# A change to a kernel

A Trainium2 kernel in Tile. Each change is traced through the code before it is run; then its result is given, and at the end why.

## The inputs

From the reference program:

~~~python
D_MODEL = 1024
BATCH = 1
SEQ = 512
DEPTH = 2
CHUNK = 64
Q_BLOCK = 128
N_A_LAYERS = DEPTH // 2
N_B_LAYERS = DEPTH - N_A_LAYERS
A_HEADS = 8
A_HEAD_DIM = D_MODEL // (2 * A_HEADS)
B_HEADS = 16
B_HEAD_DIM = D_MODEL // B_HEADS
LEFT_CHUNKS = 8
BAND_CHUNKS = LEFT_CHUNKS + 1
MAX_REL_DIST = 256
D_FF = -(-8 * D_MODEL // (3 * 256)) * 256
ROPE_THETA = 10000.0
LN_EPS = 1e-5
SUBLN_EPS = 1e-5
DEEPNORM_ALPHA = (2 * DEPTH) ** 0.25
DEEPNORM_BETA = (8 * DEPTH) ** -0.25
kernel_name = "yoco_diffattn_chunkband_deepnorm"
_drawn_inputs = setup_inputs
def setup_inputs(seed: int = 0) -> dict:
    key = jax.random.key(seed)
    ks = jax.random.split(key, 14)
    f32 = jnp.float32
    d = D_MODEL
    nrm = lambda k, shape, sc: jax.random.normal(k, shape, f32) * sc
    return {
        "x": nrm(ks[0], (BATCH, SEQ, d), 1.0),
        "a_w_qkv": nrm(ks[1], (N_A_LAYERS, d, 3 * d), d ** -0.5),
        "a_lambda": nrm(ks[2], (N_A_LAYERS, 4, A_HEAD_DIM), 0.1),
        "a_subln_g": 1.0 + nrm(ks[3], (N_A_LAYERS, 2 * A_HEAD_DIM), 0.02),
        "a_w_o": nrm(ks[4], (N_A_LAYERS, d, d), d ** -0.5 * DEEPNORM_BETA),
        "kv_w": nrm(ks[5], (d, 2 * d), d ** -0.5),
        "b_w_q": nrm(ks[6], (N_B_LAYERS, d, d), d ** -0.5),
        "b_rel_bias": nrm(ks[7], (N_B_LAYERS, B_HEADS, 2 * MAX_REL_DIST + 1), 0.2),
        "b_w_o": nrm(ks[8], (N_B_LAYERS, d, d), d ** -0.5 * DEEPNORM_BETA),
        "ln_g": 1.0 + nrm(ks[9], (DEPTH, 2, d), 0.02),
        "ln_b": nrm(ks[10], (DEPTH, 2, d), 0.02),
        "ffn_w_in": nrm(ks[11], (DEPTH, d, 2 * D_FF), d ** -0.5),
        "ffn_w_out": nrm(ks[12], (DEPTH, D_FF, d), D_FF ** -0.5 * DEEPNORM_BETA),
    }
def setup_inputs(seed=0):
    import zlib
    import numpy as np
    out = dict(_drawn_inputs(seed))
    spreads = {}
    factors = {'a_subln_g': 22.816, 'b_rel_bias': 7.216}
    for name, (base, spread) in spreads.items():
        noise = np.random.default_rng([zlib.crc32(name.encode()), seed]).standard_normal(out[name].shape)
        drawn = base * np.exp(spread * noise) if base else spread * noise
        out[name] = __import__('jax').numpy.asarray(drawn.astype(out[name].dtype))
    for name, factor in factors.items():
        out[name] = (out[name] * factor).astype(out[name].dtype)
    return out
~~~

## The kernel

This version passes the check below.

~~~python
import math
from contextlib import ExitStack
import numpy as np
import concourse.bass as bass
import concourse.tile as tile
from concourse import mybir
from concourse._compat import with_exitstack
from concourse.masks import make_identity
F32 = mybir.dt.float32
F32R = mybir.dt.float32r
BF16 = mybir.dt.bfloat16
AF = mybir.ActivationFunctionType
ALU = mybir.AluOpType
AX = mybir.AxisListType
P = 128
S = 512
D = 1024
NT = S // P
KT = D // P
HA = 8
HB = 16
DFF = 2816
NF = DFF // P
HALF = 512
ALPHA = 4 ** 0.25
LN_EPS = 1e-5
SUBLN_EPS = 1e-5
LAMBDA_INIT = 0.8 - 0.6 * math.exp(-0.3 * 0)
SCALE = 64 ** -0.5
NEG = -(2.0 ** 100)
EXT = 640
NRAW = 3
ET = mybir.EngineType
MANUAL = {ET.PE, ET.Activation, ET.DVE, ET.Pool, ET.SP}
NSPL = 4
AHEAD = 2
HELD = 6
FA = ((1000.0, 1500.0, 300.0), (700.0, 1200.0, 100.0), 26, (1000.0, 1800.0, 1500.0))
FB = ((1300.0, 1600.0, 1000.0), (1300.0, 1600.0, 1000.0), 26, (1300.0, 1600.0, 1000.0))
@with_exitstack
def trunk(ctx, tc, x, a_w_qkv, a_lambda, a_subln_g, a_w_o, kv_w, b_w_q, b_rel_bias, b_w_o,
          ln_g, ln_b, ffn_w_in, ffn_w_out, cos_t, sin_t, out):
    nc = tc.nc
    PS = bass.MemoryType.PSUM
    const = ctx.enter_context(tc.tile_pool(name="const", bufs=1))
    small = ctx.enter_context(tc.tile_pool(name="small", bufs=4))
    resid = ctx.enter_context(tc.tile_pool(name="resid", bufs=4))
    lnp = ctx.enter_context(tc.tile_pool(name="lnp", bufs=1))
    wraw = ctx.enter_context(tc.tile_pool(name="wraw", bufs=NRAW))
    wspl = ctx.enter_context(tc.tile_pool(name="wspl", bufs=NSPL))
    psp = ctx.enter_context(tc.tile_pool(name="psp", bufs=2, space=PS))
    dram = ctx.enter_context(tc.tile_pool(name="dram", bufs=1, space=bass.MemoryType.DRAM))
    def bank(tag, name):
        return psp.tile([P, HALF], F32, tag=tag, name=name)
    def pair(name):
        return psp.tile([P, 2, HALF], F32, tag="sc", name=name)
    clk = [0.0]
    pending = []
    def mm(out_, lhsT, rhs, start, stop, cost=1.0):
        nc.tensor.matmul(out_, lhsT, rhs, start=start, stop=stop)
        clk[0] += cost * (out_.free_size() / 2.4 + 3)
    def transpose(out_, in_):
        nc.tensor.transpose(out_, in_, ident)
        clk[0] += 109
    def later(ns, fn):
        pending.append((clk[0] + ns, len(pending), fn))
    def tick(everything=False):
        while pending:
            first_ = min(pending, key=lambda p_: p_[0])
            if first_[0] > clk[0] and not everything:
                break
            pending.remove(first_)
            first_[2]()
    def now(gen):
        for _ in gen:
            tick()
    def weave(main, fill):
        credit = 0.0
        def more():
            at = clk[0]
            if next(fill, None) is None:
                return None
            tick()
            return clk[0] - at
        for want in main:
            if callable(want):
                while not want():
                    credit += more()
                continue
            tick()
            credit -= want
            while credit < 0:
                got = more()
                if not got:
                    credit = 0.0
                    break
                credit += got
        now(fill)
    ident = const.tile([P, P], F32, name="ident")
    make_identity(nc, ident)
    mexp = const.tile([P, 1], F32, name="mexp")
    nc.gpsimd.memset(mexp, -0.5)
    ind = const.tile([1, P], BF16, name="ind")
    nc.vector.memset(ind[:, 0:64], 1.0)
    nc.vector.memset(ind[:, 64:P], 0.0)
    negrow = const.tile([1, 64], BF16, name="negrow")
    nc.vector.memset(negrow, NEG)
    xTh = const.tile([P, KT, S], F32R, name="xTh")
    xTl = const.tile([P, KT, S], F32R, name="xTl")
    plan, order = {}, []
    def chunk(key, w, k0, nk, c0, n, pool=False):
        order.append(key)
        plan[key] = (w.rearrange("(k p) n -> p k n", p=P)[:, k0:k0 + nk, c0:c0 + n], [nk, n], pool)
    def plan_cols(key, w, c0, pool=False):
        chunk(key, w, 0, KT, c0, P, pool)
    def plan_out(name, w, nk, held):
        for h in range(2):
            for c in range(nk // 2):
                chunk(f"{name}_{h}_{c}", w, 2 * c, 2, h * HALF, HALF, h == 1 and c >= (nk - held) // 2)
    def plan_ffn(l):
        for f in range(NF):
            plan_cols(f"g{l}_{f}", ffn_w_in[l], f * P, f < 2)
            plan_cols(f"u{l}_{f}", ffn_w_in[l], DFF + f * P, f < 2)
        plan_out(f"fo{l}", ffn_w_out[l], NF, HELD)
    def plan_values(name, w, c0, g, pool=False):
        for c in range(2):
            chunk(f"{name}_{g}_{c}", w, 4 * c, 4, c0 + g * 256, 256, pool)
    w_qkv = a_w_qkv[0]
    def plan_qk_a(h):
        plan_cols(f"q{h}", w_qkv, h * P)
        plan_cols(f"k{h}", w_qkv, D + h * P, h > 1)
    def plan_qk_b(p):
        plan_cols(f"bq{p}", b_w_q[0], p * P, p == 0)
        plan_cols(f"bk{p}", kv_w, p * P, p == 0)
    FILL_A = [("qk", 2), ("qk", 3), ("v", 2), ("qk", 4), ("qk", 5), ("v", 3), ("qk", 6), ("qk", 7)]
    FILL_B = [("qk", 2), ("qk", 3), ("v", 2), ("qk", 4), ("qk", 5), ("v", 3), ("qk", 6), ("qk", 7)]
    plan_values("va", w_qkv, 2 * D, 0)
    plan_qk_a(0)
    plan_values("va", w_qkv, 2 * D, 1)
    plan_qk_a(1)
    for kind, i in FILL_A:
        plan_qk_a(i) if kind == "qk" else plan_values("va", w_qkv, 2 * D, i, True)
    plan_out("oa", a_w_o[0], KT, KT)
    plan_ffn(0)
    plan_qk_b(0)
    plan_values("vb", kv_w, D, 0)
    plan_qk_b(1)
    plan_values("vb", kv_w, D, 1)
    for kind, i in FILL_B:
        plan_qk_b(i) if kind == "qk" else plan_values("vb", kv_w, D, i, True)
    plan_out("ob", b_w_o[0], KT, KT)
    plan_ffn(1)
    raws, splits = {}, {}
    state = {"raw": 0, "split": 0, "live": 0, "taken": 0}
    def fetch():
        i = state["raw"]
        if i < len(order):
            src, shape, _ = plan[order[i]]
            raws[i] = wraw.tile([P] + shape, F32, tag="raw", name=f"raw_{order[i]}")
            nc.sync.dma_start(raws[i], src)
            state["raw"] += 1
    def advance():
        while state["live"] < NSPL and state["split"] < min(len(order), state["taken"] + AHEAD):
            i = state["split"]
            key = order[i]
            _, shape, pool = plan[key]
            raw = raws.pop(i)
            hi = wspl.tile([P] + shape, F32R, tag="hi", name=f"hi_{key}")
            nc.scalar.copy(hi, raw)
            lo = wspl.tile([P] + shape, F32R, tag="lo", name=f"lo_{key}")
            (nc.gpsimd if pool else nc.vector).tensor_sub(lo, raw, hi.bitcast(F32))
            splits[key] = (hi, lo)
            state["split"] += 1
            state["live"] += 1
            fetch()
    def take(key):
        assert order[state["taken"]] == key, (order[state["taken"]], key)
        state["taken"] += 1
        advance()
        return splits[key]
    def free(key):
        del splits[key]
        state["live"] -= 1
        advance()
    def feature_major(ps, w, lo=0, hi=S):
        wh, wl = w
        n = 0
        for kt in range(KT):
            for w_, x_ in ((wh, xTh), (wh, xTl), (wl, xTh)):
                mm(ps, w_[:, kt, :], x_[:, kt, lo:hi], start=(n == 0), stop=(n == 3 * KT - 1))
                n += 1
            yield True
    def token_major(ps, sh, sl, wh, wl, first, last):
        for i, (s_, w_) in enumerate(((sh, wh), (sh, wl), (sl, wh))):
            mm(ps, s_, w_, start=(first and i == 0), stop=(last and i == 2))
    def transpose_split(src, t):
        for g in range(2):
            pt = bank("sm", f"xt_ps_{t}_{g}")
            for j in range(4):
                transpose(pt[:, j * P:(j + 1) * P], src[:, (4 * g + j) * P:(4 * g + j + 1) * P])
            pv = pt.rearrange("p (j q) -> p j q", j=4)
            dh = xTh[:, 4 * g:4 * g + 4, t * P:(t + 1) * P]
            dl = xTl[:, 4 * g:4 * g + 4, t * P:(t + 1) * P]
            nc.scalar.copy(dh, pv)
            nc.vector.tensor_sub(dl, pv, dh.bitcast(F32))
    def ln_params(l, i):
        g = lnp.tile([P, D], F32, tag="g", name=f"ln_g_{l}_{i}")
        b = lnp.tile([P, D], F32, tag="b", name=f"ln_b_{l}_{i}")
        nc.sync.dma_start(g, ln_g[l, i:i + 1, :].broadcast_to([P, D]))
        nc.sync.dma_start(b, ln_b[l, i:i + 1, :].broadcast_to([P, D]))
        return g, b
    def residual(y, ps, h, st):
        ys = y[:, h * HALF:(h + 1) * HALF]
        nc.vector.scalar_tensor_tensor(ys, ys, ALPHA, ps, op0=ALU.mult, op1=ALU.add)
        nc.vector.bn_stats(st[:, h, :], ys)
    def layer_norm(y, st, g, b, name, done_=None):
        mv = small.tile([P, 2], F32, tag="mv", name=f"mv_{name}")
        nc.vector.bn_aggr(mv, st)
        rs = small.tile([P, 1], F32, tag="rs", name=f"rs_{name}")
        nc.gpsimd.tensor_scalar_add(rs, mv[:, 1:2], LN_EPS)
        nc.gpsimd.tensor_tensor(rs, rs, mexp, op=ALU.pow)
        for h in range(2):
            sl = slice(h * HALF, (h + 1) * HALF)
            nc.vector.scalar_tensor_tensor(y[:, sl], y[:, sl], mv[:, 0:1], g[:, sl],
                                           op0=ALU.subtract, op1=ALU.mult)
        for h in range(2):
            sl = slice(h * HALF, (h + 1) * HALF)
            nc.vector.scalar_tensor_tensor(y[:, sl], y[:, sl], rs, b[:, sl], op0=ALU.mult, op1=ALU.add)
            if done_:
                done_(sl)
    def project_out(sth, stl, nk, get_xres, banks0, lead, held, gate, ln, tr, name):
        def step(b, t, k, w_, j):
            ts_ = slice(t * P, (t + 1) * P)
            token_major(b, sth(k)[:, ts_], stl(k)[:, ts_], w_[0][:, j, :], w_[1][:, j, :], k == 0, k == nk - 1)
            return True
        b01 = banks0(0)
        ws = []
        for c in range(lead // 2):
            while not gate(2 * c + 1):
                yield True
            ws.append(take(f"{name}_0_{c}"))
            for j in range(2):
                for t in range(2):
                    yield step(b01[t], t, 2 * c + j, ws[c], j)
        while not gate(-1):
            yield True
        b23 = banks0(1)
        for c in range(lead // 2):
            for j in range(2):
                for t in range(2):
                    yield step(b23[t], 2 + t, 2 * c + j, ws[c], j)
            free(f"{name}_0_{c}")
        xres = get_xres()
        for c in range(lead // 2, nk // 2):
            while not gate(2 * c + 1):
                yield True
            w_ = take(f"{name}_0_{c}")
            for j in range(2):
                for t in range(NT):
                    yield step((b01 + b23)[t], t, 2 * c + j, w_, j)
            free(f"{name}_0_{c}")
        sts = []
        for t in range(NT):
            sts.append(small.tile([P, 2, 6], F32, tag="st", name=f"st_{name}_{t}"))
        for t in (2, 3, 0, 1) if lead else range(NT):
            residual(xres[t], (b01 + b23)[t], 0, sts[t])
        pa, pb = pair(f"{name}_1a"), pair(f"{name}_1b")
        banks = [pa[:, 0, :], pa[:, 1, :], pb[:, 0, :], pb[:, 1, :]]
        split = (nk - held) // 2
        for c in range(split):
            w_ = take(f"{name}_1_{c}")
            for j in range(2):
                for t in range(NT):
                    yield step(banks[t], t, 2 * c + j, w_, j)
            free(f"{name}_1_{c}")
        ws = []
        for t in range(NT):
            for i in range(held // 2):
                if t == 0:
                    ws.append(take(f"{name}_1_{split + i}"))
                for j in range(2):
                    yield step(banks[t], t, 2 * (split + i) + j, ws[i], j)
                if t == NT - 1:
                    free(f"{name}_1_{split + i}")
            residual(xres[t], banks[t], 1, sts[t])
            ln(t, xres[t], sts[t])
            if tr and t in (1, 2):
                tr(t - 1, xres[t - 1])
    def swiglu(l, xres, pre, ln, tr):
        with tc.tile_pool(name=f"hp{l}", bufs=1, reuse_waits="tile") as hp, \
                tc.tile_pool(name=f"fp{l}", bufs=2, reuse_waits="tile") as fp:
            hs = [hp.tile([P, 2, S], F32R, name=f"h_{l}_{f}") for f in range(NF)]
            def gate_up(f, gu, w, lo, hi, last):
                n = hi - lo
                for i, nm in enumerate("gu"):
                    now(feature_major(gu[:, i, lo:hi], w[i], lo, hi))
                    if last:
                        free(f"{nm}{l}_{f}")
                sg = fp.tile([P, S], F32, tag="sg", name=f"sg_{l}_{f}_{lo}")
                nc.scalar.activation(sg[:, :n], gu[:, 0, lo:hi], AF.Silu)
                nc.vector.tensor_mul(sg[:, :n], sg[:, :n], gu[:, 1, lo:hi])
                h = hs[f]
                nc.scalar.copy(h[:, 0, lo:hi], sg[:, :n])
                nc.vector.tensor_sub(h[:, 1, lo:hi], sg[:, :n], h[:, 0, lo:hi].bitcast(F32))
            def weights(f):
                return take(f"g{l}_{f}"), take(f"u{l}_{f}")
            pre[0]()
            pairs = [(pair(f"gu_{l}_{f}"), weights(f)) for f in range(2)]
            for f in range(2):
                gate_up(f, *pairs[f], 0, S // 2, False)
            pre[1]()
            for f in range(2):
                gate_up(f, *pairs[f], S // 2, S, True)
            for f in range(2, NF):
                gate_up(f, pair(f"gu_{l}_{f}"), weights(f), 0, S, True)
            def banks0(i):
                return [bank(("sm", "pj")[i], f"f{l}_0_{i}{j}") for j in range(2)]
            now(project_out(lambda k: hs[k][:, 0, :], lambda k: hs[k][:, 1, :], NF, lambda: xres,
                            banks0, 0, HELD, lambda k: True, ln, tr, f"fo{l}"))
    values_done = [0]
    def value_quarter(g, banks, name):
        ws = [take(f"{name}_{g}_{c}") for c in range(2)]
        def part(i):
            for t in (2 * i, 2 * i + 1):
                b = banks[i][:, (t % 2) * 256:(t % 2) * 256 + 256]
                for k in range(KT):
                    ts_ = slice(t * P, (t + 1) * P)
                    w_ = ws[k // 4]
                    token_major(b, xTh[:, k, ts_], xTl[:, k, ts_], w_[0][:, k % 4, :], w_[1][:, k % 4, :],
                                k == 0, k == KT - 1)
                    if t == NT - 1 and k % 4 == 3:
                        free(f"{name}_{g}_{k // 4}")
                    yield True
                nc.scalar.copy(vt[t][:, g * 256:(g + 1) * 256], b)
            if i:
                values_done[0] = g + 1
        return part(0), part(1)
    def value_fill(g, name):
        banks = [bank("pj", f"{name}_ps{i}_{g}") for i in range(2)]
        for p_ in value_quarter(g, banks, name):
            yield from p_
    def scores(sc, q, k, qt):
        kend = (qt + 1) * P
        N = max(kend, 256)
        qs = slice(qt * P, (qt + 1) * P)
        for i, (a, b) in enumerate(((0, 0), (0, 1), (1, 0))):
            for m in range(2):
                ms = slice(m * 64, (m + 1) * 64)
                mm(sc[:, m, :N], q[a][ms, qs], k[b][ms, :N], start=(i == 0), stop=False)
        for m in range(2):
            mm(sc[:, m, kend - 64:kend], ind, negrow, start=False, stop=True)
    xin = []
    for t in range(NT):
        xt = resid.tile([P, D], F32, tag="res", name=f"xin_{t}")
        nc.sync.dma_start(xt, x[0, t * P:(t + 1) * P, :])
        xin.append(xt)
        if t < 2:
            fetch()
    while state["raw"] < NRAW:
        fetch()
    phase = ExitStack()
    oTp = phase.enter_context(tc.tile_pool(name="oTa", bufs=1))
    ap1 = phase.enter_context(tc.tile_pool(name="ap1", bufs=1))
    ap2 = phase.enter_context(tc.tile_pool(name="ap2", bufs=2))
    oTh = oTp.tile([P, KT, S], F32R, name="oTh")
    oTl = oTp.tile([P, KT, S], F32R, name="oTl")
    cosb = ap1.tile([P, S], F32, name="cosb")
    sinb = ap1.tile([P, S], F32, name="sinb")
    nc.sync.dma_start(cosb, cos_t)
    nc.sync.dma_start(sinb, sin_t)
    lam_in = ap1.tile([P, 4, 64], F32, name="lam_in")
    nc.sync.dma_start(lam_in.rearrange("p a b -> p (a b)"),
                      a_lambda.rearrange("o a b -> o (a b)").broadcast_to([P, 256]))
    gsub = ap1.tile([P, P], F32, name="gsub")
    nc.sync.dma_start(gsub, a_subln_g[0:1, :].broadcast_to([P, P]))
    qk = {}
    def qk_a(h):
        res = {}
        def rope(nm, scale, ps):
            r = ap2.tile([P, S], F32, tag="r", name=f"{nm}r_{h}")
            nc.scalar.copy(r, ps)
            sw = ap2.tile([P, S], F32, tag="sw", name=f"{nm}sw_{h}")
            for b in range(4):
                nc.sync.dma_start(sw[b * 32:(b + 1) * 32, :], r[(b ^ 1) * 32:((b ^ 1) + 1) * 32, :])
            rc = ap2.tile([P, S], F32, tag="rc", name=f"{nm}rc_{h}")
            nc.vector.tensor_mul(rc, r, cosb)
            def turn():
                nc.gpsimd.tensor_mul(sw, sw, sinb)
            def add():
                nc.vector.tensor_add(rc, rc, sw)
                hi = ap2.tile([P, S], F32R, tag=nm + "h", name=f"{nm}h_{h}")
                nc.scalar.activation(hi, rc, AF.Copy, scale=scale)
                res[nm + "h"] = hi
            def low():
                hi = res[nm + "h"]
                lo = ap2.tile([P, S], F32R, tag=nm + "l", name=f"{nm}l_{h}")
                nc.vector.scalar_tensor_tensor(lo, rc, scale, hi.bitcast(F32), op0=ALU.mult, op1=ALU.subtract)
                res[nm] = (hi, lo)
                if "q" in res and "k" in res:
                    qk[h] = (res["q"], res["k"])
            later(3500, turn)
            later(5200, add)
            later(6200, low)
        for nm, scale in (("q", SCALE), ("k", 1.0)):
            w = take(f"{nm}{h}")
            ps = bank("pj", f"{nm}_ps_{h}")
            yield from feature_major(ps, w)
            free(f"{nm}{h}")
            rope(nm, scale, ps)
    va, vb = pair("va_ps0"), pair("va_ps1")
    vbank = [va[:, 0, 0:256], va[:, 1, 0:256], vb[:, 0, 0:256], vb[:, 1, 0:256]]
    def first_values(t, c, w_):
        ts_ = slice(t * P, (t + 1) * P)
        for j in range(4):
            k = 4 * c + j
            token_major(vbank[t], xTh[:, k, ts_], xTl[:, k, ts_], w_[0][:, j, :], w_[1][:, j, :],
                        k == 0, k == KT - 1)
    transpose_split(xin[0], 0)
    w0 = take("va_0_0")
    transpose_split(xin[1], 1)
    first_values(0, 0, w0)
    first_values(1, 0, w0)
    w1 = take("va_0_1")
    transpose_split(xin[2], 2)
    first_values(0, 1, w1)
    first_values(1, 1, w1)
    transpose_split(xin[3], 3)
    for t in (2, 3):
        for c, w_ in ((0, w0), (1, w1)):
            first_values(t, c, w_)
    free("va_0_0")
    free("va_0_1")
    vt = []
    for t in range(NT):
        vt.append(resid.tile([P, D], F32, tag="res", name=f"va_{t}"))
    for t in range(NT):
        nc.scalar.copy(vt[t][:, 0:256], vbank[t])
    values_done[0] = 1
    now(qk_a(0))
    now(value_fill(1, "va"))
    lam_m = ap1.tile([P, 2, 64], F32, name="lam_m")
    nc.vector.tensor_mul(lam_m, lam_in[:, 0:4:2, :], lam_in[:, 1:4:2, :])
    lam_s = ap1.tile([P, 2], F32, name="lam_s")
    nc.vector.tensor_reduce(lam_s, lam_m, axis=AX.X, op=ALU.add)
    lam_e = ap1.tile([P, 2], F32, name="lam_e")
    nc.scalar.activation(lam_e, lam_s, AF.Exp)
    nlam = ap1.tile([P, 1], F32, name="nlam")
    nc.vector.tensor_sub(nlam, lam_e[:, 1:2], lam_e[:, 0:1])
    nc.vector.tensor_scalar_add(nlam, nlam, -LAMBDA_INIT)
    nc.vector.tensor_scalar_mul(gsub, gsub, 1.0 - LAMBDA_INIT)
    now(qk_a(1))
    def unit_a(h, qt):
        kend = (qt + 1) * P
        n_ = f"{h}_{qt}"
        q, k = qk[h]
        sc = pair(f"sc_{n_}")
        scores(sc, q, k, qt)
        nm = small.tile([P, 2], F32, tag="nm", name=f"nm_{n_}")
        nc.vector.tensor_reduce(nm, sc[:, :, :kend], axis=AX.X, op=ALU.max, negate=True)
        e = ap2.tile([P, 2, HALF], F32, tag="e", name=f"e_{n_}")
        s = small.tile([P, 2], F32, tag="s", name=f"s_{n_}")
        for m in range(2):
            nc.scalar.activation(e[:, m, :kend], sc[:, m, :kend], AF.Exp, bias=nm[:, m:m + 1],
                                 accum_out=s[:, m:m + 1])
        yield
        r = small.tile([P, 2], F32, tag="r", name=f"r_{n_}")
        nc.vector.reciprocal(r, s)
        c = small.tile([P, 1], F32, tag="c", name=f"c_{n_}")
        nc.vector.scalar_tensor_tensor(c, s[:, 0:1], r[:, 1:2], nlam, op0=ALU.mult, op1=ALU.mult)
        nc.vector.scalar_tensor_tensor(e[:, 0, :kend], e[:, 1, :kend], c, e[:, 0, :kend],
                                       op0=ALU.mult, op1=ALU.add)
        yield
        pt = bank("sm", f"at_{n_}")
        for kt in range(qt + 1):
            transpose(pt[:, kt * P:(kt + 1) * P], e[:, 0, kt * P:(kt + 1) * P])
        aT = ap2.tile([P, HALF], F32, tag="aT", name=f"aT_{n_}")
        nc.scalar.copy(aT[:, :kend], pt[:, :kend])
        yield
        for kt in range(qt + 1):
            mm(pt[:, 0:P], aT[:, kt * P:(kt + 1) * P], vt[kt][:, h * P:(h + 1) * P],
               start=(kt == 0), stop=(kt == qt), cost=4.0)
        sq = ap2.tile([P, P], F32, tag="sq", name=f"sq_{n_}")
        ms = small.tile([P, 1], F32, tag="ms", name=f"ms_{n_}")
        nc.scalar.activation(sq, pt[:, 0:P], AF.Square, scale=r[:, 0:1], accum_out=ms)
        nc.gpsimd.tensor_scalar(ms, ms, 1.0 / P, SUBLN_EPS, op0=ALU.mult, op1=ALU.add)
        rr = small.tile([P, 1], F32, tag="rr", name=f"rr_{n_}")
        nc.gpsimd.tensor_tensor(rr, ms, mexp, op=ALU.pow)
        nc.gpsimd.tensor_tensor(rr, rr, r[:, 0:1], op=ALU.mult)
        yield
        nc.vector.scalar_tensor_tensor(sq, pt[:, 0:P], rr, gsub, op0=ALU.mult, op1=ALU.mult)
        yield
        transpose(pt[:, P:2 * P], sq)
        oh = oTh[:, h, qt * P:(qt + 1) * P]
        nc.scalar.copy(oh, pt[:, P:2 * P])
        nc.vector.tensor_sub(oTl[:, h, qt * P:(qt + 1) * P], pt[:, P:2 * P], oh.bitcast(F32))
        yield
    done = {"o": -1, "s": False}
    def attention_a():
        units = [(h, qt) for h in range(HA) for qt in range(NT)]
        live = {}
        nu = len(units)
        for i in range(nu + 2):
            fs = FA[0] if i < FA[2] else FA[1] if i < nu else FA[3]
            if i < nu:
                h = units[i][0]
                yield lambda: h in qk and 2 * values_done[0] > h
                live[i] = unit_a(*units[i])
                next(live[i])
                done["s"] = i == nu - 1
                yield fs[0]
            if i >= 2:
                next(live[i - 2])
                next(live.pop(i - 2))
                done["o"] = units[i - 2][0] - (units[i - 2][1] < NT - 1)
            if 0 <= i - 1 < nu:
                next(live[i - 1])
                if i < nu:
                    next(live[i])
                yield fs[1]
                next(live[i - 1])
                yield fs[2]
            elif i < nu:
                next(live[i])
    def fill(lst, qkf, name, oproj):
        for kind, i in lst:
            yield from (qkf(i) if kind == "qk" else value_fill(i, name))
        yield from oproj
    def o_proj(oh, ol, res_src, l, name):
        def get_xres():
            del xres[:]
            for t in range(NT):
                xt = resid.tile([P, D], F32, tag="res", name=f"{name}_x_{t}")
                nc.sync.dma_start(xt, res_src(t))
                xres.append(xt)
            lng.append(ln_params(l, 0))
            return xres
        def banks0(i):
            if i == 0:
                return [bank("pj", f"{name}_0_{j}") for j in range(2)]
            pa = pair(f"{name}_0_23")
            return [pa[:, 0, :], pa[:, 1, :]]
        def gate(k):
            return done["s"] if k < 0 else done["o"] >= k
        yield from project_out(
            lambda k: oh[:, k, :], lambda k: ol[:, k, :], KT, get_xres, banks0, 6, 8, gate,
            lambda t, xr, st: layer_norm(xr, st, *lng[-1], f"{l}0_{t}"),
            lambda t, xr: transpose_split(xr, t), name)
    xres, lng = [], []
    extd = dram.tile([HB, EXT], F32, name="extd")
    skew = dram.tile([HB, P, EXT], F32, name="skew")
    tab = ap1.tile([HB, 513], F32, name="tab")
    nc.sync.dma_start(tab, b_rel_bias[0])
    nc.sync.dma_start(extd[:, 255:EXT], tab[:, 0:EXT - 255])
    lead = ap1.tile([HB, 255], F32, name="lead")
    nc.vector.tensor_copy(lead, tab[:, 0:1].broadcast_to([HB, 255]))
    nc.sync.dma_start(extd[:, 0:255], lead)
    weave(attention_a(), fill(FILL_A, qk_a, "va", o_proj(oTh, oTl, lambda t: x[0, t * P:(t + 1) * P, :], 0, "oa")))
    tick(True)
    phase.close()
    lng.append(ln_params(0, 1))
    x2d = dram.tile([S, D], F32, name="x2d")
    for h in range(HB):
        nc.gpsimd.dma_start(skew[h], extd[h:h + 1, :].broadcast_to([P, EXT]))
    def ln_01(t, xr, st):
        layer_norm(xr, st, *lng[-1], f"01_{t}")
        nc.sync.dma_start(x2d[t * P:(t + 1) * P, :], xr)
    def pre(xr):
        return [lambda: transpose_split(xr[2], 2), lambda: transpose_split(xr[3], 3)]
    swiglu(0, xres, pre(xres), ln_01, lambda t, xr: transpose_split(xr, t))
    phase = ExitStack()
    oTp = phase.enter_context(tc.tile_pool(name="oTb", bufs=1, reuse_waits="tile"))
    bp1 = phase.enter_context(tc.tile_pool(name="bp1", bufs=1, reuse_waits="tile"))
    bp2 = phase.enter_context(tc.tile_pool(name="bp2", bufs=2, reuse_waits="tile"))
    oTh = oTp.tile([P, KT, S], F32R, name="oTh1")
    oTl = oTp.tile([P, KT, S], F32R, name="oTl1")
    def qk_b(p):
        parts = [("bq", SCALE), ("bk", 1.0)]
        res = []
        def split_(nm, scale, ps):
            hi = bp2.tile([P, S], F32R, tag=nm + "h", name=f"{nm}h_{p}")
            lo = bp2.tile([P, S], F32R, tag=nm + "l", name=f"{nm}l_{p}")
            nc.scalar.activation(hi, ps, AF.Copy, scale=scale)
            nc.vector.scalar_tensor_tensor(lo, ps, scale, hi.bitcast(F32), op0=ALU.mult, op1=ALU.subtract)
            res.append((hi, lo))
        if p == 0:
            ws = [take(f"{nm}{p}") for nm, _ in parts]
            pss = [bank("pj", f"{nm}_ps_{p}") for nm, _ in parts]
            for lo in (0, S // 2):
                for w, ps, (nm, _) in zip(ws, pss, parts):
                    now(feature_major(ps[:, lo:lo + S // 2], w, lo, lo + S // 2))
                    if lo:
                        free(f"{nm}{p}")
                yield True
            for (nm, scale), ps in zip(parts, pss):
                split_(nm, scale, ps)
        else:
            for nm, scale in parts:
                w = take(f"{nm}{p}")
                ps = bank("pj", f"{nm}_ps_{p}")
                yield from feature_major(ps, w)
                free(f"{nm}{p}")
                split_(nm, scale, ps)
        qk[p] = res
    qk = {}
    pre_b = pre(xres)
    pre_b[0]()
    first = qk_b(0)
    next(first)
    va = pair("vb_ps_0")
    values_done[0] = 0
    v0 = value_quarter(0, [va[:, 0, :], va[:, 1, :]], "vb")
    pre_b[1]()
    vt = []
    for t in range(NT):
        vt.append(resid.tile([P, D], F32, tag="res", name=f"vb_{t}"))
    now(v0[0])
    now(first)
    now(v0[1])
    now(qk_b(1))
    now(value_fill(1, "vb"))
    KOFF = 384
    PW = 3 * KOFF + HALF
    held = {}
    def prepare_b(p):
        vs = bp1.tile([P, NT, 2, 2, 64], F32R, tag="vs", name=f"vs_{p}")
        for kt in range(NT):
            vv = vt[kt][:, p * P:(p + 1) * P].rearrange("p (h e) -> p h e", h=2)
            nc.scalar.copy(vs[:, kt, :, 0, :], vv)
            nc.gpsimd.tensor_sub(vs[:, kt, :, 1, :], vv, vs[:, kt, :, 0, :].bitcast(F32))
        pth, ptl = [], []
        for m in range(2):
            ph = bp1.tile([P, PW], F32R, tag=f"pth{m}", name=f"pth_{2 * p + m}")
            pl = bp1.tile([P, PW], F32R, tag=f"ptl{m}", name=f"ptl_{2 * p + m}")
            for z in (ph, pl):
                nc.gpsimd.memset(z[:, 3 * KOFF + 256:3 * KOFF + 384].bitcast(F32), 0.0)
            pth.append(ph)
            ptl.append(pl)
        held[p] = (vs, pth, ptl)
    def load_bias(p):
        bias = []
        for m in range(2):
            h = 2 * p + m
            bt = bp1.tile([P, HALF], F32, tag=f"bias{m}", name=f"bias_{h}")
            nc.sync.dma_start(bt, bass.AP(tensor=skew.tensor, offset=skew.offset + h * P * EXT + P - 1,
                                          ap=[[EXT - 1, P], [1, HALF]]))
            bias.append(bt)
        biases[p] = bias
    biases = {}
    def unit_b(p, qt):
        q, k = qk[p]
        bias = biases[p]
        kend = (qt + 1) * P
        n_ = f"b{p}_{qt}"
        sc = pair(f"sc_{n_}")
        scores(sc, q, k, qt)
        e = bp2.tile([P, 2, HALF], F32, tag="e", name=f"e_{n_}")
        mx = small.tile([P, 2], F32, tag="nm", name=f"mx_{n_}")
        s = small.tile([P, 2], F32, tag="s", name=f"s_{n_}")
        for m in range(2):
            nc.vector.tensor_tensor_reduce(
                out=e[:, m, :kend], in0=sc[:, m, :kend], in1=bias[m][:, HALF - kend:HALF],
                scale=1.0, scalar=-3.0e38, op0=ALU.add, op1=ALU.max, accum_out=mx[:, m:m + 1])
        nc.vector.tensor_scalar_mul(mx, mx, -1.0)
        for m in range(2):
            nc.scalar.activation(e[:, m, :kend], e[:, m, :kend], AF.Exp, bias=mx[:, m:m + 1],
                                 accum_out=s[:, m:m + 1])
        yield
        r = small.tile([P, 2], F32, tag="r", name=f"r_{n_}")
        nc.vector.reciprocal(r, s)
        for m in range(2):
            nc.vector.tensor_scalar_mul(e[:, m, :kend], e[:, m, :kend], r[:, m:m + 1])
        yield
        _, pth, ptl = held[p]
        for m in range(2):
            pt = bank("sm", f"pt_{n_}_{m}")
            for kt in range(qt + 1):
                transpose(pt[:, kt * P:(kt + 1) * P], e[:, m, kt * P:(kt + 1) * P])
            dh = pth[m][:, qt * P:qt * P + P]
            dl = ptl[m][:, qt * P:qt * P + P]
            pv = pt[:, 0:P]
            if qt:
                ap = [[KOFF, qt + 1], [1, P]]
                dh = bass.AP(tensor=dh.tensor, offset=dh.offset, ap=[dh.ap[0]] + ap)
                dl = bass.AP(tensor=dl.tensor, offset=dl.offset, ap=[dl.ap[0]] + ap)
                pv = pt.rearrange("p (k q) -> p k q", k=NT)[:, 0:qt + 1, :]
            nc.scalar.copy(dh, pv)
            nc.vector.tensor_sub(dl, pv, dh.bitcast(F32))
        yield
    def values_b(p):
        vs, pth, ptl = held.pop(p)
        ot = bp2.tile([P, S], F32, tag="ot", name=f"ot_{p}")
        for m in range(2):
            po = bank("sm", f"po_{p}_{m}")
            for kt, lo in ((0, 0), (1, 128), (2, 256), (3, 256)):
                for i, src in enumerate((pth[m], ptl[m])):
                    mm(po[:, lo:S], vs[:, kt, m, :, :].rearrange("p a e -> p (a e)"),
                       src[:, kt * KOFF + lo:kt * KOFF + S],
                       start=(kt == 0 and i == 0), stop=(kt == NT - 1 and i == 1))
            tl = bp2.tile([64, S], F32, tag="tl", name=f"tl_{p}_{m}")
            nc.scalar.copy(tl, po[64:P, :])
            nc.vector.tensor_add(ot[m * 64:(m + 1) * 64, :], po[0:64, :], tl)
        nc.scalar.copy(oTh[:, p, :], ot)
        nc.vector.tensor_sub(oTl[:, p, :], ot, oTh[:, p, :].bitcast(F32))
    def attention_b():
        units = [(p, qt) for p in range(HB // 2) for qt in range(NT)]
        live = {}
        nu = len(units)
        load_bias(0)
        for i in range(nu + 2):
            fs = FB[0] if i < FB[2] else FB[1] if i < nu else FB[3]
            if i < nu:
                p, qt = units[i]
                yield lambda: p in qk and 2 * values_done[0] > p
                live[i] = unit_b(p, qt)
                next(live[i])
                done["s"] = i == nu - 1
                yield fs[0]
            if i >= 2 and units[i - 2][1] == NT - 1:
                values_b(units[i - 2][0])
                done["o"] = units[i - 2][0]
                yield fs[1]
            if i < nu:
                next(live[i])
                if qt == 1 or i == 0:
                    prepare_b(p) if p not in held else None
                if qt == NT - 1 and p + 1 < HB // 2:
                    load_bias(p + 1)
            if 0 <= i - 1 < nu:
                next(live.pop(i - 1))
                yield fs[2]
    done["o"], done["s"] = -1, False
    weave(attention_b(), fill(FILL_B, qk_b, "vb", o_proj(oTh, oTl, lambda t: x2d[t * P:(t + 1) * P, :], 1, "ob")))
    tick(True)
    phase.close()
    lng.append(ln_params(1, 1))
    def ln_11(t, xr, st):
        layer_norm(xr, st, *lng[-1], f"11_{t}",
                   lambda sl: nc.sync.dma_start(out[0, t * P:(t + 1) * P, sl], xr[:, sl]))
    swiglu(1, xres, pre(xres), ln_11, None)
def _rope():
    inv = (10000.0 ** (-np.arange(0, 64, 2, dtype=np.float64) / 64)).astype(np.float32)
    ang = np.arange(S, dtype=np.float32)[None, :] * inv[:, None]
    cos = np.cos(ang.astype(np.float64)).astype(np.float32)
    sin = np.sin(ang.astype(np.float64)).astype(np.float32)
    return (np.ascontiguousarray(np.concatenate([cos, cos, cos, cos], 0)),
            np.ascontiguousarray(np.concatenate([-sin, sin, -sin, sin], 0)))
_INS = ['x', 'a_w_qkv', 'a_lambda', 'a_subln_g', 'a_w_o', 'kv_w', 'b_w_q', 'b_rel_bias', 'b_w_o',
        'ln_g', 'ln_b', 'ffn_w_in', 'ffn_w_out']
_OUTS = [((1, S, D), 'float32')]
def kernel(**inputs):
    import concourse.bacc as _bacc
    from concourse.bass_utils import run_bass_kernel_spmd as _run
    nc = _bacc.Bacc("TRN2", target_bir_lowering=False, num_devices=1)
    cos, sin = _rope()
    named = [(n, np.ascontiguousarray(inputs[n])) for n in _INS] + [("cos", cos), ("sin", sin)]
    arrays, args = {}, []
    for name, a in named:
        arrays[f"in_{name}_dram"] = a
        args.append(nc.dram_tensor(f"in_{name}_dram", a.shape, mybir.dt.from_np(a.dtype), kind="ExternalInput").ap())
    for i, (shape, dtype) in enumerate(_OUTS):
        dt = mybir.dt.from_np(np.dtype(dtype))
        args.append(nc.dram_tensor(f"out_{i}_dram", shape, dt, kind="ExternalOutput").ap())
    with tile.TileContext(nc) as tc:
        with tc.manual_schedule(engines=MANUAL):
            trunk(tc, *args)
    r = _run(nc, [arrays], core_ids=[0])
    got = tuple(r.results[0][f"out_{i}_dram"] for i in range(len(_OUTS)))
    return got[0]
~~~

## The check

Each version is built for the chip and then run in the instruction-level simulator with its race detector on. The run must end, and the outputs must be finite and agree with the reference within bounds. A version can fail by a data race, a semaphore race, a deadlock, NaN or inf, wrong values, a read of memory that it has not written, or a refusal by the build. The simulator fills memory that was never written with NaN and refuses most reads of bytes that still belong to an earlier tile. Tile gives a tile its slot at its first write; tiles of one tag take their slots in the order in which the code first writes them, while other ready work may be reordered; a deadlock over slots is found when the kernel is built.

## Change 1, to the kernel above

~~~diff
--- before.py
+++ after.py
@@ -35,8 +35,8 @@
 NSPL = 4
 AHEAD = 2
 HELD = 6
-FA = ((1000.0, 1500.0, 300.0), (700.0, 1200.0, 100.0), 26, (1000.0, 1800.0, 1500.0))
-FB = ((1300.0, 1600.0, 1000.0), (1300.0, 1600.0, 1000.0), 26, (1300.0, 1600.0, 1000.0))
+FA = ((1000.0, 1200.0, 700.0), (600.0, 600.0, 400.0), 26, (600.0, 1300.0, 1300.0))
+FB = ((1300.0, 1200.0, 300.0), (800.0, 800.0, 200.0), 26, (2000.0, 1600.0, 1000.0))
 @with_exitstack
 def trunk(ctx, tc, x, a_w_qkv, a_lambda, a_subln_g, a_w_o, kv_w, b_w_q, b_rel_bias, b_w_o,
           ln_g, ln_b, ffn_w_in, ffn_w_out, cos_t, sin_t, out):
@@ -312,6 +312,8 @@
             for f in range(2):
                 gate_up(f, *pairs[f], S // 2, S, True)
             for f in range(2, NF):
+                if l == 0 and f - 2 < HB:
+                    nc.sync.dma_start(skew[f - 2], extd[f - 2:f - 1, :].broadcast_to([P, EXT]))
                 gate_up(f, pair(f"gu_{l}_{f}"), weights(f), 0, S, True)
             def banks0(i):
                 return [bank(("sm", "pj")[i], f"f{l}_0_{i}{j}") for j in range(2)]
@@ -331,7 +333,8 @@
                     if t == NT - 1 and k % 4 == 3:
                         free(f"{name}_{g}_{k // 4}")
                     yield True
-                nc.scalar.copy(vt[t][:, g * 256:(g + 1) * 256], b)
+            for t in (2 * i, 2 * i + 1):
+                nc.scalar.copy(vt[t][:, g * 256:(g + 1) * 256], banks[i][:, (t % 2) * 256:(t % 2) * 256 + 256])
             if i:
                 values_done[0] = g + 1
         return part(0), part(1)
@@ -407,6 +410,12 @@
             yield from feature_major(ps, w)
             free(f"{nm}{h}")
             rope(nm, scale, ps)
+    extd = dram.tile([HB, EXT], F32, name="extd")
+    skew = dram.tile([HB, P, EXT], F32, name="skew")
+    tab = ap1.tile([HB, 513], F32, name="tab")
+    nc.sync.dma_start(tab, b_rel_bias[0])
+    nc.sync.dma_start(extd[:, 255:EXT], tab[:, 0:EXT - 255])
+    lead = ap1.tile([HB, 255], F32, name="lead")
     va, vb = pair("va_ps0"), pair("va_ps1")
     vbank = [va[:, 0, 0:256], va[:, 1, 0:256], vb[:, 0, 0:256], vb[:, 1, 0:256]]
     def first_values(t, c, w_):
@@ -438,6 +447,8 @@
     values_done[0] = 1
     now(qk_a(0))
     now(value_fill(1, "va"))
+    nc.vector.tensor_copy(lead, tab[:, 0:1].broadcast_to([HB, 255]))
+    nc.sync.dma_start(extd[:, 0:255], lead)
     lam_m = ap1.tile([P, 2, 64], F32, name="lam_m")
     nc.vector.tensor_mul(lam_m, lam_in[:, 0:4:2, :], lam_in[:, 1:4:2, :])
     lam_s = ap1.tile([P, 2], F32, name="lam_s")
@@ -476,6 +487,7 @@
         aT = ap2.tile([P, HALF], F32, tag="aT", name=f"aT_{n_}")
         nc.scalar.copy(aT[:, :kend], pt[:, :kend])
         yield
+        pt = bank("sm", f"o_{n_}")
         for kt in range(qt + 1):
             mm(pt[:, 0:P], aT[:, kt * P:(kt + 1) * P], vt[kt][:, h * P:(h + 1) * P],
                start=(kt == 0), stop=(kt == qt), cost=4.0)
@@ -489,17 +501,18 @@
         yield
         nc.vector.scalar_tensor_tensor(sq, pt[:, 0:P], rr, gsub, op0=ALU.mult, op1=ALU.mult)
         yield
-        transpose(pt[:, P:2 * P], sq)
+        pt = bank("sm", f"ot_{n_}")
+        transpose(pt[:, 0:P], sq)
         oh = oTh[:, h, qt * P:(qt + 1) * P]
-        nc.scalar.copy(oh, pt[:, P:2 * P])
-        nc.vector.tensor_sub(oTl[:, h, qt * P:(qt + 1) * P], pt[:, P:2 * P], oh.bitcast(F32))
+        nc.scalar.copy(oh, pt[:, 0:P])
+        nc.vector.tensor_sub(oTl[:, h, qt * P:(qt + 1) * P], pt[:, 0:P], oh.bitcast(F32))
         yield
     done = {"o": -1, "s": False}
     def attention_a():
         units = [(h, qt) for h in range(HA) for qt in range(NT)]
         live = {}
         nu = len(units)
-        for i in range(nu + 2):
+        for i in range(nu + 3):
             fs = FA[0] if i < FA[2] else FA[1] if i < nu else FA[3]
             if i < nu:
                 h = units[i][0]
@@ -507,20 +520,20 @@
                 live[i] = unit_a(*units[i])
                 next(live[i])
                 done["s"] = i == nu - 1
-                yield fs[0]
-            if i >= 2:
+            yield fs[0]
+            if i >= 3:
+                next(live.pop(i - 3))
+                done["o"] = units[i - 3][0] - (units[i - 3][1] < NT - 1)
+            if 0 <= i - 2 < nu:
                 next(live[i - 2])
-                next(live.pop(i - 2))
-                done["o"] = units[i - 2][0] - (units[i - 2][1] < NT - 1)
+            if i < nu:
+                next(live[i])
+            yield fs[1]
+            if 0 <= i - 2 < nu:
+                next(live[i - 2])
             if 0 <= i - 1 < nu:
                 next(live[i - 1])
-                if i < nu:
-                    next(live[i])
-                yield fs[1]
-                next(live[i - 1])
-                yield fs[2]
-            elif i < nu:
-                next(live[i])
+            yield fs[2]
     def fill(lst, qkf, name, oproj):
         for kind, i in lst:
             yield from (qkf(i) if kind == "qk" else value_fill(i, name))
@@ -546,21 +559,11 @@
             lambda t, xr, st: layer_norm(xr, st, *lng[-1], f"{l}0_{t}"),
             lambda t, xr: transpose_split(xr, t), name)
     xres, lng = [], []
-    extd = dram.tile([HB, EXT], F32, name="extd")
-    skew = dram.tile([HB, P, EXT], F32, name="skew")
-    tab = ap1.tile([HB, 513], F32, name="tab")
-    nc.sync.dma_start(tab, b_rel_bias[0])
-    nc.sync.dma_start(extd[:, 255:EXT], tab[:, 0:EXT - 255])
-    lead = ap1.tile([HB, 255], F32, name="lead")
-    nc.vector.tensor_copy(lead, tab[:, 0:1].broadcast_to([HB, 255]))
-    nc.sync.dma_start(extd[:, 0:255], lead)
     weave(attention_a(), fill(FILL_A, qk_a, "va", o_proj(oTh, oTl, lambda t: x[0, t * P:(t + 1) * P, :], 0, "oa")))
     tick(True)
     phase.close()
     lng.append(ln_params(0, 1))
     x2d = dram.tile([S, D], F32, name="x2d")
-    for h in range(HB):
-        nc.gpsimd.dma_start(skew[h], extd[h:h + 1, :].broadcast_to([P, EXT]))
     def ln_01(t, xr, st):
         layer_norm(xr, st, *lng[-1], f"01_{t}")
         nc.sync.dma_start(x2d[t * P:(t + 1) * P, :], xr)
@@ -714,20 +717,20 @@
                 live[i] = unit_b(p, qt)
                 next(live[i])
                 done["s"] = i == nu - 1
-                yield fs[0]
+            yield fs[0]
             if i >= 2 and units[i - 2][1] == NT - 1:
                 values_b(units[i - 2][0])
                 done["o"] = units[i - 2][0]
-                yield fs[1]
             if i < nu:
                 next(live[i])
-                if qt == 1 or i == 0:
-                    prepare_b(p) if p not in held else None
+                if (qt == 1 or i == 0) and p not in held:
+                    prepare_b(p)
                 if qt == NT - 1 and p + 1 < HB // 2:
                     load_bias(p + 1)
+            yield fs[1]
             if 0 <= i - 1 < nu:
                 next(live.pop(i - 1))
-                yield fs[2]
+            yield fs[2]
     done["o"], done["s"] = -1, False
     weave(attention_b(), fill(FILL_B, qk_b, "vb", o_proj(oTh, oTl, lambda t: x2d[t * P:(t + 1) * P, :], 1, "ob")))
     tick(True)
~~~

### Trace

**1. The diff, hunk by hunk.**
- FA and FB: new fill budgets for `weave`, which decide where fill instructions fall in program order.
- `swiglu`: 16 row DMAs extd→skew on `nc.sync` at l=0, f=2..17, replacing 16 on gpsimd.
- `value_quarter`: both 256-column copies of a bank come after both groups.
- extd, skew, tab and lead: declared and partly filled earlier. The lead copy comes after `value_fill(1, "va")`.
- `unit_a`: three "sm" banks per unit (at, o, ot) in place of one.
- `attention_a`: one stage deeper, `range(nu + 3)`, unconditional yields.
- `attention_b`: `yield fs[0]`, `fs[1]` and `fs[2]` become unconditional.

**2. Skew and extd.** Do the names exist before use? The closure variables are bound before `swiglu(0, ...)` runs. f-2 goes 0..15, so all 16 rows of skew are written, and `load_bias(0)` follows. extd[:,255:640] and extd[:,0:255] are both written before then, the second after `tensor_copy(lead, ...)`, whose source tab was loaded earlier. The bias read reaches row p at column 127-p+j, at most 638, so it stays inside EXT=640. Plain HWDGE copies with a broadcast source are legal. This closes.

**3. Value copies.** Bank i holds t even in columns 0:256 and t odd in 256:512. The odd group's start clears written-bits over the bank. The Trainium skill's PSUM page says only bits are cleared and unwritten bytes keep their data, and the even group has ended by then. Copying both afterwards reads correct sums. `values_done` rises after the copies.

**4. Stages of `unit_a`.** Unit j gets stages 1 and 2 at i=j, stage 3 at j+1, stages 4 and 5 at j+2, and stage 6 at j+3. That makes six `next` calls for six yields. At i=34, `live.pop(31)` runs stage 6. The "sm" order per iteration is ot(i-3), o(i-2), at(i-1). o(i-2) is last read in stage 5, before at(i-1) is written, and ot is read at once. Two slots suffice for this order. e lives from i to i+1, aT from stage 3 to 4, sq from 4 to 6: two slots each. r (4 slots) is read at j+2. `done["o"]` is set after oTh is written. `transpose_split` inside the output projection comes after gate(7), so it does not meet a held o bank.

**5. Pacing in A.** The q and k split tiles have two slots per tag, so qh of head h+2 waits for every score of head h. Could it be issued too early? q2 ends at fill 5192, in i=1's last yield. Its `add` comes 5200 clock units later, near the end of i=2, after stage 3 of unit 1. The next relevant PE work is scores(0,3), whose sc slot was already read by earlier instructions. q3's `add` falls about i=6, after ot(3) was copied. The estimate puts both on the safe side, though the margin is thin.

**6. Pacing in B: budget.** `weave` counts only fill clock. A fill step for p≥1 is three matmuls of 512 columns: 3·(213.3+3)=649. A projection has 8 steps, 5192. The requested total under the new FB[0]=(1300,1200,300), with credit starting at 0, is:
- i=0: 1300, 2500, 2800.
- i=1: 4100 at `yield fs[0]`, then 5300 at `yield fs[1]`.

After 8 steps credit is 5192-5300=-108, so a ninth `more()` runs inside i=1's `yield fs[1]`. That resume leaves `feature_major`, runs `free("bq2")` and `split_("bq", SCALE, ps)`, then starts bk2. So ACT receives `nc.scalar.activation(hi, ...)` for bqh of p=2 and DVE its lo, before `next(live.pop(0))` of i=1.

**7. What does that hi wait for?** bp2 has bufs=2. Tag "bqh" is held by p=0 and p=1, so the p=2 tile needs p=0's slot. Its readers are scores of units (0,0)..(0,3), and units 2 and 3 have not been issued. The ACT queue, which the skill calls strict FIFO, stops there until PE runs scores(0,3) at i=3. DVE stops at lo likewise.

**8. Does PE reach scores(0,3)?** The PE order from there is:
- i=1, stage 3 of unit 0: `pt = bank("sm", ...)` for m=0 and m=1 takes both "sm" slots. Their readers, `nc.scalar.copy(dh, pv)` and `tensor_sub(dl, ...)`, are queued behind the stopped hi and lo.
- i=2: scores(0,2). The sc slot of unit 0 was read by DVE at i=0, so this runs.
- i=2, stage 3 of unit 1: the m=0 bank needs a third "sm" slot, which frees only after unit 0's ACT copy and DVE subtraction.
- i=3: scores(0,3), behind those transposes in PE's queue.

The cycle is: PE transposes of unit 1 → ACT copy of unit 0 → ACT hi of bq2 → release of bq0 → PE scores(0,3) → PE transposes of unit 1.

**9. Can order escape it?** MANUAL names all five engines, so each keeps the written order. In the old version the requests were 1300 at i=0, then 2600 and 3600 at i=1, then 4900 and 5900 at i=2. The 5192 mark was crossed in `fs[2]` of i=2, after stage 3 of unit 1. The next main work was scores(0,3), so no cycle existed. The new unconditional yields and FB values moved the split a whole iteration earlier.

**10. Remaining places.** For both output projections, `get_xres` falls near i=33, after the last read of vt (i=33 stage 4 in A, `prepare_b(7)` at i=29 in B). `values_b(p-1)` still precedes `prepare_b(p)`.

**11. Weighing.** No race, stale read or illegal operand was found. The slot cycle in attention B follows from fixed budgets and fixed queue order, so it holds on every schedule. The build should find it before any value is computed. The forecast is a deadlock over the "bqh" and "sm" slots.

Verdict before the run: it deadlocks (chance of passing: 8 in 100).

### Result

The version deadlocked.

~~~text
DeadlockException: Deadlock detected!
Tile raw_bq4_6016 (needed by I-6017, InstDMACopy from kernel.py::160) is waiting for a slot of tag 'raw' of pool 'wraw' (bufs=3); all of that tag's slots are held by raw_bk3_5806, raw_vb_2_0_5812, raw_vb_2_1_5939.
Tile bqh_2_6008 (needed by I-6010, InstActivation from kernel.py::585) is waiting for a slot of tag 'bqh' of pool 'bp2' (bufs=2); all of that tag's slots are held by bqh_0_5672, bqh_1_5761.
Tile pt_b0_1_0_6063 (needed by I-6064, InstMatmult from kernel.py::63) is waiting for a slot of tag 'sm' of pool 'psp' (bufs=2); all of that tag's slots are held by pt_b0_0_0_6022, pt_b0_0_1_6026.
If the tiles on a line above must be live at the same time, raise bufs= for their tag or give some of them another tag.
  line 766, in kernel: with tile.TileContext(nc) as tc:
~~~

## Trying a fix

Steps 6 to 8 found this: request 5300 passes 5192 in `fs[1]` of i=1. Bqh_2 waits behind bqh_0 and bqh_1, and pt_b0_1_0 behind pt_b0_0_0 and pt_b0_0_1; raw_bq4 waits downstream. Bq3 slips alike: 16500 passes 15573 in i=5. `FB[0]` must delay both.

~~~diff
--- before.py
+++ after.py
@@ -37,5 +37,5 @@
 HELD = 6
 FA = ((1000.0, 1200.0, 700.0), (600.0, 600.0, 400.0), 26, (600.0, 1300.0, 1300.0))
-FB = ((1300.0, 1200.0, 300.0), (800.0, 800.0, 200.0), 26, (2000.0, 1600.0, 1000.0))
+FB = ((1000.0, 1200.0, 300.0), (800.0, 800.0, 200.0), 26, (2000.0, 1600.0, 1000.0))
 @with_exitstack
 def trunk(ctx, tc, x, a_w_qkv, a_lambda, a_subln_g, a_w_o, kv_w, b_w_q, b_rel_bias, b_w_o,
~~~

Requests reach 4700 at `fs[1]` of i=1 and 14700 at i=5, so the bq2 and bq3 splits fall in `fs[0]` of i=2 and i=6. The preceding "sm" copies are then already queued, and PE can reach scores(0,3) and scores(1,3). Later heads meet released slots; gates at i=16, 20, 24 and 28 force missing fill. No SBUF is added. The remaining risk is a later fault hidden by this one. Chance of passing: 85 in 100.

The patched version passed the check.

The run confirms the new `FB[0]`: the check no longer finds a deadlock, though the patched version was not run on a chip. "15573" should be 24·649 = 15576; no run showed the bq3 stop by itself. The patch cures the ring by placement, without a guard, and gives up 300 of request per iteration up to i=25. `FA` places the rope splits of layer A by numbers too; a guard would suit both.

## Why change 1 failed

The deciding rule comes from code and message: MANUAL keeps each engine's written order, and the first write of a new tile, while both slots of its two-slot tag are held, stops its engine until one of the tiles holding them has had its last use. Before the change, requests reached only 4900 by i=2's first yield, so the bq2 split fell in i=2's last yield, after unit 1's transposes, with only fill matmuls of bk2 on PE between it and scores(0,3).

On a chip. The build stops while the instructions are being ordered, so no program exists and nothing reaches a chip.

The trace in hindsight. The forecast of the trace was right; steps 6 to 8 decided it, and the message names tiles of both tags.

Step 10 is false in "`get_xres` falls near i=33". Fill before it is 6·16·649 + 2·32·329 + 24·649 = 98936. The requests total 94600 in A and 92800 in B, or 85000 in B in the patched version, so it runs after the attention generator has ended. The last vt reads still precede it.

Step 5 rested on a clock estimate ("though the margin is thin"). The message lists no layer-A tile, and the patched version passed with the same `FA`, so that placement held.

The raw_bq4 line was not foreseen. Step 6 stopped at bq2 and did not carry the sum on to bq3.

To carry over. When fill budgets or yields of a hand-ordered weave change, sum the requests against the fill steps for every head. Locate each write that reuses a slot, whatever the number of slots of its tag, and check that the old tile's last reader is already issued, or that neither that reader nor anything in front of it needs work queued behind the write.
